# A change to a kernel

A Trainium2 kernel in raw Bass. Each change is traced through the code before it is run; then its result is given, and at the end why.

## The inputs

From the reference program:

~~~python
D_MODEL = 1024
BATCH = 1
SEQ = 256
DEPTH = 1
POOL_WIDTH = D_MODEL // 2
POOL_WINDOWS = (2, 4, 8, 16)
POOL_GROUPS = len(POOL_WINDOWS)
POOL_GC = POOL_WIDTH // POOL_GROUPS
HEAD_DIM = 64
ATTN_HEADS = (D_MODEL // 2) // HEAD_DIM
ATTN_WIDTH = ATTN_HEADS * HEAD_DIM
MOBA_BLOCK = 256
MOBA_TOPK = 3
QUERY_CHUNK = 64
ROPE_THETA = 500000.0
ROT_DIM = HEAD_DIM // 4
N_BRANCH = 2
IN_WIDTH = 2 * POOL_WIDTH + 4 * ATTN_WIDTH + N_BRANCH * D_MODEL
EPS = 1e-6
DEPTH_2 = 2
CHUNK = 64
Q_BLOCK = 128
N_HEADS_SB = 8
N_HEADS_DIFF = 4
N_HEADS_CHUNK = D_MODEL // HEAD_DIM
D_SB = N_HEADS_SB * HEAD_DIM
D_DIFF = N_HEADS_DIFF * 2 * HEAD_DIM
D_MIX = D_SB + D_DIFF
D_IN_EVEN = 3 * D_SB + 3 * D_DIFF
ROT_DIM_2 = HEAD_DIM // 4
LEFT_CHUNKS = 8
BAND = (LEFT_CHUNKS + 1) * CHUNK
REL_CLIP = 128
N_REL = 2 * REL_CLIP + 1
D_FF_DENSE = 2816
N_EXPERTS = 8
TOP_K = 2
D_FF_EXPERT = 3584
RMS_EPS = 1e-6
N_EVEN = (DEPTH_2 + 1) // 2
N_ODD = DEPTH_2 // 2
F32 = jnp.float32
DEPTH_3 = 2
def setup_inputs(seed=0):
    out = dict(first_inputs(seed))
    for name, value in second_inputs(seed + 1).items():
        if name != "x":
            out[name + "_2"] = value
    for name, value in third_inputs(seed + 2).items():
        if name != "x":
            out[name + "_3"] = value
    return out
def setup_inputs(seed=0):
    import zlib
    import numpy as np
    out = dict(_drawn_inputs(seed))
    spreads = {}
    factors = {'b_ada': 2.69,
     'ev_q_norm_2': 3.016,
     'od_attn_norm_2': 2.671,
     'od_q_norm_2': 3.609,
     'od_k_norm_2': 3.009,
     'nsa_pe_k_3': 64.0,
     'nsa_pe_v_3': 4.875,
     'norm_g_3': 3.029,
     'nsa_w_ck1_3': 4.294,
     'nsa_w_ck2_3': 4.076}
    for name, (base, spread) in spreads.items():
        noise = np.random.default_rng([zlib.crc32(name.encode()), seed]).standard_normal(out[name].shape)
        drawn = base * np.exp(spread * noise) if base else spread * noise
        out[name] = jnp.asarray(drawn.astype(out[name].dtype))
    for name, factor in factors.items():
        out[name] = (out[name] * factor).astype(out[name].dtype)
    return out
~~~

## The kernel

This version passes the check below. Parts that the changes do not touch are left out, as marked.

~~~python
from contextlib import ExitStack
import numpy as np
import concourse.bass as bass
from concourse import mybir
F32 = mybir.dt.float32
F32R = mybir.dt.float32r
BF16 = mybir.dt.bfloat16
I32 = mybir.dt.int32
ALU = mybir.AluOpType
ACT = mybir.ActivationFunctionType
AX = mybir.AxisListType
S = 256
# ... lines 13 to 83 left out
def build(nc, t):
    ctx = ExitStack()
    with ctx:
# ... lines 87 to 90 left out
        X = sb("X", [128, TT, D])
# ... lines 92 to 95 left out
        P = sb("P", [128, TT, 5120])
# ... lines 97 to 103 left out
        identb = sb("identb", [128, 128], BF16)
        UNSEEN = sb("UNSEEN", [128, 256])
        half = sb("half", [128, 2])
        mask_past = sb("mask_past", [128, 384], BF16)
        past01 = sb("past01", [128, 128])
        neg_tri = sb("neg_tri", [128, 128])
        neg_ones = sb("neg_ones", [128, 128])
        ones = sb("ones", [128, 128])
        scr = sb("scr", [128, 1920])
# ... lines 113 to 116 left out
        stat = sb("stat", [128, 64])
# ... lines 118 to 122 left out
        bank = [ctx.enter_context(nc.psum_tensor(f"bank{b}", [128, 512], F32)) for b in range(8)]
# ... lines 124 to 252 left out
        act_chain = sem("act_chain")
        turn_ready, turn_act, turn_dve = sem("turn_ready"), sem("turn_act"), sem("turn_dve")
        proj_act = sem("proj_act")
# ... lines 256 to 258 left out
        class Transposes:
# ... lines 260 to 268 left out
            def pe(self, pe, ready=lambda i: None, first=0, end=None):
                for i in range(first, self.n if end is None else end):
                    ready(i)
                    if i >= 4 and self.split:
                        pe.wait_ge(turn_dve, self.bd + i - 3)
                    elif i >= 4:
                        pe.wait_ge(turn_dve if i % 2 else turn_act, (self.bd if i % 2 else self.ba) + (i - 4) // 2 + 1)
                    for j, (src, _, _) in enumerate(self.items[2 * i:2 * i + 2]):
                        for tt in range(TT):
                            last = nc.tensor.transpose(self.at(i)[:, j * S + tt * 128:j * S + tt * 128 + 128],
                                                       src(tt), ident[:, :])
                    last.then_inc(turn_ready, 1)
            def act(self, act, first=0, end=None):
                for i in range(first, self.n if end is None else end, 1 if self.split else 2):
                    act.wait_ge(turn_ready, self.b + i + 1)
                    for j, (_, dest, scale) in enumerate(self.items[2 * i:2 * i + 2]):
                        last = nc.scalar.activation(dest[0] if self.split else dest, self.at(i)[:, j * S:j * S + S],
                                                    ACT.Copy, scale=1.0 if scale is None else scale)
                    last.then_inc(turn_act, 1)
            def dve(self, dve, first=0, end=None):
                for i in range(first if self.split else 1, self.n if end is None else end, 1 if self.split else 2):
                    if self.split:
                        dve.wait_ge(turn_act, self.ba + i + 1)
                    else:
                        dve.wait_ge(turn_ready, self.b + i + 1)
                    for j, (_, dest, scale) in enumerate(self.items[2 * i:2 * i + 2]):
                        src = self.at(i)[:, j * S:j * S + S]
                        if self.split:
                            last = nc.vector.scalar_tensor_tensor(out=dest[1], in0=src, scalar=1.0 if scale is None else scale,
                                                                  in1=dest[0].bitcast(F32), op0=ALU.mult, op1=ALU.subtract)
                        elif scale is None:
                            last = nc.vector.tensor_copy(dest, src)
                        else:
                            last = nc.vector.tensor_scalar(dest, src, scale, None, ALU.mult)
                    last.then_inc(turn_dve, 1)
            def at(self, i):
                return bank[self.banks[i % len(self.banks)]]
            def wait(self, eng):
                eng.wait_ge(turn_act, self.ba + self.na)
                if self.nd:
                    eng.wait_ge(turn_dve, self.bd + self.nd)
            def wait_tiles(self, eng, n):
                eng.wait_ge(turn_dve, self.bd + -(-n // 2))
        class HeadTransposes:
# ... lines 313 to 320 left out
            def pe(self, pe, first=0, end=None):
                for i in range(first, self.n if end is None else end):
                    key, srcs, _, _ = self.groups[i]
                    if i >= 4:
                        pe.wait_ge(turn_dve if i % 2 else turn_act, (self.bd if i % 2 else self.ba) + (i - 4) // 2 + 1)
                    for j, src in enumerate(srcs):
                        for tt in range(TT):
                            at_ = j * S + (1 - tt if key else tt) * 128
                            last = nc.tensor.transpose(bank[4 + i % 4][:, at_:at_ + 128], src(tt), ident[:, :])
                    last.then_inc(turn_ready, 1)
            def act(self, act, first=0, end=None):
                for i in range(first, self.n if end is None else end, 2):
                    key, _, dest, how = self.groups[i]
                    src = bank[4 + i % 4][:, :]
                    act.wait_ge(turn_ready, self.b + i + 1)
                    nc.scalar.activation(dest, src, ACT.Copy, scale=how).then_inc(turn_act, 1)
            def dve(self, dve, first=0, end=None):
                for i in range(first + 1, self.n if end is None else end, 2):
                    key, _, dest, how = self.groups[i]
                    src = bank[4 + i % 4][:, :]
                    dve.wait_ge(turn_ready, self.b + i + 1)
                    nc.vector.tensor_scalar(dest, src, how, None, ALU.mult).then_inc(turn_dve, 1)
            def wait(self, eng):
                eng.wait_ge(turn_act, self.ba + self.na)
                eng.wait_ge(turn_dve, self.bd + self.nd)
            def wait_queries(self, eng):
                eng.wait_ge(turn_act, self.ba + 2)
# ... lines 348 to 352 left out
        class Project:
# ... lines 354 to 357 left out
            def pe(self, pe, operand, beside={}, late=None, by_parts=0):
                steps = [(c, part) for part in range(2) for c in range(by_parts)]
                steps += [(c, part) for c in range(by_parts, len(self.jobs)) for part in range(len(self.jobs[c][0]))]
                for c, part in steps:
                    chunks, width, _, _ = self.jobs[c]
                    if part == 0 and c in beside:
                        beside[c]()
                    if part == 0 and c >= 2:
                        pe.wait_ge(proj_act, self.ba + c - 1)
                    n, k0, nk = chunks[part]
                    if (c, part) in beside:
                        beside[c, part]()
                    wt = take(pe, n)
                    order = [(tt, k) for tt in range(TT) for k in range(nk)]
                    if c == 0:
                        order = [(tt, k) for k in range(nk) for tt in range(TT)]
                    for tt, k in order:
                        if late and c == 0 and tt == 0 and k0 + k == 2:
                            late()
                        if c == 0 and tt == 0:
                            operand.wait_tiles(pe, k0 + k + 1)
                        last = three(bank[(2 * c + tt) % 4][:, 0:width], self.lhs(k0 + k, tt), wt, k,
                                     k0 + k == 0, k0 + k == KD - 1, check=True)
                    last.then_inc(consumed, 1)
            def act(self, act, beside={}, during={}):
                for c, (chunks, width, dest, func) in enumerate(self.jobs):
                    split_until(act, beyond(chunks[-1][0], SPLIT - 1))
                    if c in during:
                        during[c]()
                    used(act, chunks[-1][0])
                    for tt in range(TT):
                        last = nc.scalar.activation(dest(tt), bank[(2 * c + tt) % 4][:, 0:width], func,
                                                    scale=stat[:, self.scale + tt:self.scale + tt + 1]
                                                    if self.scale is not None else 1.0)
                    last.then_inc(proj_act, 1)
                    if c in beside:
                        beside[c]()
            def dve(self, dve, beside={}, during={}):
                for c, (chunks, _, _, _) in enumerate(self.jobs):
                    split_until(dve, beyond(chunks[-1][0], SPLIT - 1))
                    if c in during:
                        during[c]()
                    if c in beside:
                        dve.wait_ge(proj_act, self.ba + c + 1)
                        beside[c]()
            def wait(self, eng):
                eng.wait_ge(proj_act, self.ba + len(self.jobs))
# ... lines 405 to 437 left out
            def wait(self, eng):
                used(eng, self.chunks[-1][0])
        class Attention:
            def __init__(self, units, dv, bias, finish, pe_mask=None, bias_ready=None, fourth=E_COLS, spare_ready=None):
                self.spare_ready = spare_ready
                self.units, self.dv, self.bias, self.finish = units, dv, bias, finish
                self.pe_mask, self.bias_ready = pe_mask, bias_ready
# ... lines 445 to 451 left out
            def scores(self, pe, p):
                pair_ = (2 * p, 2 * p + 1)
                if p == 1 and self.spare_ready:
                    self.spare_ready(pe)
                if p >= 2:
                    pe.wait_ge(maxed, self.u + (2 * p if p > 2 else 2))
                if self.pe_mask:
                    for i in pair_:
                        nc.tensor.matmul(self.score_bank(i)[:, 0:384], identb[:, :], self.pe_mask[:, :], start=True, stop=False,
                                         skip_group_check=True)
                for t0, (a, n) in enumerate(((0, 128), (128, 256))):
                    for i in pair_:
                        q, k, _ = self.units[i]
                        last = nc.tensor.matmul(self.score_bank(i)[:, a:a + n], q[:, a:a + 128], k[:, 128 - 128 * t0:256],
                                                start=not self.pe_mask, stop=True, skip_group_check=True)
# ... lines 467 to 476 left out
            def weigh(self, pe, j):
# ... lines 478 to 481 left out
                v, p, o = self.units[j][2], PT[j % 2], slice(uu * self.dv, (uu + 1) * self.dv)
                nc.tensor.matmul(bank[g % 2 * 2][:, o], p[:, 0:128], v(0), start=True, stop=True,
                                 skip_group_check=True)
                nc.tensor.matmul(bank[g % 2 * 2 + 1][:, o], p[:, 128:256], v(1), start=True, stop=False,
                                 skip_group_check=True)
                nc.tensor.matmul(bank[g % 2 * 2 + 1][:, o], p[:, 256:384], v(0), start=False, stop=True,
                                 skip_group_check=True).then_inc(valued, 1)
            def pe(self, pe, early=None):
                N = len(self.units) // 2
                for p in range(N + 2):
                    if p < N:
                        self.scores(pe, p)
                    if early and p == N:
                        pe.wait_ge(maxed, self.u + 2 * N)
                        early()
                    for a in range(2):
                        if 1 <= p <= N:
                            self.turn(pe, 2 * (p - 1) + a)
                        if p >= 2:
                            self.weigh(pe, 2 * (p - 2) + a)
            def act(self, act):
                for i in range(len(self.units)):
                    g, uu = i // self.G, i % self.G
                    act.wait_ge(maxed, self.u + i + 1)
                    if uu == 0 and g >= 2:
                        act.wait_ge(grouped, self.g + g - 1)
                    for t0, (a, n) in enumerate(((0, 128), (128, 256))):
                        e = self.E[i % 4][:, a:a + n]
                        last = nc.scalar.activation(e, e, ACT.Exp, bias=nmax[:, i % 4, t0:t0 + 1], scale=-1.0,
                                                    accum_out=rs[:, g % 2, t0, uu:uu + 1])
                    last.then_inc(exped, 1)
            def highest(self, dve, i):
                if self.bias_ready:
                    self.bias_ready(dve, i)
# ... lines 516 to 518 left out
                for t0, (a, n) in enumerate(((0, 128), (128, 256))):
                    last = nc.vector.tensor_tensor_reduce(out=self.E[i % 4][:, a:a + n], in0=self.score_bank(i)[:, a:a + n],
                                                          in1=self.bias(i, t0), scale=1.0, scalar=3.0e38,
# ... lines 522 to 529 left out
            def dve(self, dve, early=None):
                N, G = len(self.units) // 2, self.G
                for p in range(N + 3):
                    for a in range(2):
                        if p < N:
                            self.highest(dve, 2 * p + a)
                    for a in range(2):
                        if 1 <= p <= N:
                            self.copy(dve, 2 * (p - 1) + a)
                    if early and p == N:
                        early()
                    if p >= 3 and (2 * (p - 3) + 1) % G == G - 1:
                        g = (2 * (p - 3) + 1) // G
                        dve.wait_ge(valued, self.u + (g + 1) * G)
                        link(dve, nc.vector.reciprocal(rr[:, :, 0:G], rs[:, g % 2, :, 0:G]))
                        self.finish(dve, g)
            def wait(self, eng):
                eng.wait_ge(grouped, self.g + len(self.units) // self.G)
# ... lines 548 to 555 left out
        def query_pairs(c0, n, first, scale):
            return [(pcols(c0, i), pair(QT, first // 2 + i), scale) for i in range(n // 2)]
        def key_pairs(c0, n, first):
            return [(pcols(c0, i), pair(KT, first // 2 + i), 1.0) for i in range(n // 2)]
        def head(h, first=0, key=None):
            rows = slice(64 * (h % 2), 64 * (h % 2) + 64)
            return QT[rows, first + h // 2, :], KT[rows, first + (h // 2 if key is None else key), :]
# ... lines 563 to 587 left out
        ADA_SUM = {(kind, h): P[:, i, 512 * h:512 * h + 512] for i, kind in enumerate(("scale", "shift")) for h in range(2)}
        ADA_GATE = QT[:, 4:8, :].rearrange("p k s -> p (k s)")
        ada_summed, gate_zero, gate_bias = sem("ada_summed"), sem("gate_zero"), sem("gate_bias")
        SCALE, SHIFT = stat[:, 8:16], stat[:, 16:24]
# ... lines 592 to 627 left out
        def masked(i, t0):
            return UNSEEN[:, 0:128 * (1 + t0)]
        def mask_number(n):
            def ready(dve, i):
                if i == 0:
                    dve.wait_ge(mask_set, n)
            return ready
        def values(c0, n):
            return lambda kt: P[:, kt, c0:c0 + n]
        A1 = Attention([(*head(h), values(2048 + 64 * h, 64)) for h in range(8)], 64, masked,
                       plain_finish(lambda: A1), bias_ready=mask_number(1), fourth=E_KEYS)
        roped2 = sem("roped2")
        T2 = Transposes(normed(("g_final", 0), X), split=True)
        P2 = Project([(c_in2[i], 512, pcol(in2_order[i], 512), ACT.Copy) for i in range(6)], xt, scale=2)
# ... lines 642 to 648 stand in the diff
        def diff_finish(dve, g):
            odd = rr[:, :, 0:4].rearrange("p t (h m) -> p t h m", m=2)[:, :, :, 1]
            link(dve, nc.vector.tensor_scalar(odd, odd, lam[:, 0:1], None, ALU.mult))
            for tt in range(TT):
                tmp = P[:, tt, 0:512].rearrange("p (u d) -> p u d", d=128)
                link(dve, nc.vector.tensor_tensor(tmp, A2.bank_of(g, tt), per_head(tt, 4, 128), ALU.mult))
                pair = P[:, tt, 0:512].rearrange("p (h m d) -> p h m d", m=2, d=128)
                last = nc.vector.tensor_tensor(O[:, tt, 512 + 256 * g:768 + 256 * g].rearrange("p (h d) -> p h d", d=128),
                                               pair[:, :, 0, :], pair[:, :, 1, :], ALU.add)
# ... lines 658 to 664 stand in the diff
        ffn_silu, ffn_mul, ffn_T, ffn_Th, ffn_Tl = (sem("ffn_" + x) for x in ("silu", "mul", "T", "Th", "Tl"))
        ht = lambda kt, tt: (HTH[:, kt, tt * 128:tt * 128 + 128], HTL[:, kt, tt * 128:tt * 128 + 128])
        DOWN = [OutProduct(c_down[f], ht) for f in range(NF)]
        HID = P[:, 0, 0:2048].rearrange("p (f t n) -> p f t n", f=2, t=TT)
        def gate_bank(f, tt):
# ... lines 670 to 674 left out
        P4 = Project([(c_in3[i], 512, pcol(512 * i, 512), ACT.Copy) for i in range(6)], xt, scale=0)
# ... lines 676 to 681 left out
        A4 = Attention([(*head(h), values(2048 + 64 * h, 64)) for h in range(16)], 64, rel_bias,
                       plain_finish(lambda: A4), bias_ready=rel_ready)
# ... lines 684 to 742 left out
        P6 = Project([(c_in4[0], 512, pcol(0, 512), ACT.Copy), (c_f, 16, lambda tt: FX[:, tt, :], ACT.Copy)]
                     + [(c_in4[i], 512, pcol(512 * i, 512), ACT.Copy) for i in range(1, 6)]
                     + [(c_z4[i], 512, pcol(3072 + 512 * i, 512), ACT.Silu) for i in range(2)], xt, scale=0)
# ... lines 746 to 762 left out
        A6 = Attention([(*head(h), values(2048 + 64 * h, 64)) for h in range(16)], 64, c_bias,
                       plain_finish(lambda: A6), pe_mask=mask_past, bias_ready=c_ready)
# ... lines 765 to 768 left out
        P7 = Project([(c_in5[i], 512, pcol(in5_order[i], 512), ACT.Copy) for i in range(5)]
                     + [(c_g5, 48, pcol(2560, 48), ACT.Sigmoid)]
                     + [(c_z5[i], 512, pcol(3072 + 512 * i, 512), ACT.Silu) for i in range(2)], xt, scale=0)
# ... lines 772 to 814 left out
        A7 = Attention([(*head(h, key=b * 4 + h // 4), values((1792, 2304)[b] + 64 * (h // 4), 64))
                              for b in range(2) for h in range(16)], 64, masked, nsa_finish, bias_ready=last_ready,
                       spare_ready=lambda pe: pe.wait_ge(q_o, 2))
# ... lines 818 to 826 left out
        def link_act(act, ins):
            counts["act"] += 1
            ins.then_inc(act_chain, 1)
            act.wait_ge(act_chain, counts["act"])
# ... lines 831 to 840 left out
        def accumulate(dve, n):
# ... lines 842 to 852 left out
            if last_:
                ins.then_inc(ada_summed, 1)
                dve.wait_ge(ada_summed, 2 * h + (1 if kind == "scale" else 2))
# ... lines 856 to 888 left out
        def roots(act, view):
            counts["act_root"] = counts.get("act_root", 0) + 1
            act.wait_ge(ss_ready, counts["act_root"])
            nc.scalar.activation(view, view, ACT.Sqrt).then_inc(ms_ready, 1)
        def rms(dve):
# ... lines 894 to 897 left out
            nc.vector.reciprocal(stat[:, 0:2], stat[:, 0:2]).then_inc(ss_ready, 1)
        def scaled(eng, kind="root"):
            eng.wait_ge(ms_ready, counts[kind])
        def rms_act(act, scratch):
            for tt in range(TT):
                counts["act_rms"] = counts.get("act_rms", 0) + 1
                act.wait_ge(x_ready, counts["act_rms"])
                nc.scalar.activation(scratch[:, tt, :], X[:, tt, :], ACT.Square,
                                     accum_out=stat[:, tt:tt + 1]).then_inc(squared, 1)
            roots(act, stat[:, 0:2])
        def square(act, tt, src, col0=0, to=1):
            nc.scalar.activation(P[:, to, tt * D:tt * D + D], src[:, tt, :], ACT.Square,
                                 accum_out=stat[:, col0 + tt:col0 + tt + 1]).then_inc(squared, 1)
# ... lines 911 to 916 left out
        def late_tiles(pe, seam, T):
            pe.wait_ge(x_half, 4 * seam + 3)
            return lambda: T.pe(pe, halves_ready(pe, seam), 2)
# ... lines 920 to 926 left out
        def add_to_x(dve, seam, last_part, T, before=lambda: None, beside=lambda: None, outs=lambda half, tt: bank[2 * tt + half]):
# ... lines 928 to 960 left out
        def head_sums(dve, c0):
# ... lines 962 to 969 left out
            nc.vector.tensor_scalar(stat[:, 16:48], stat[:, 16:48], 1.0 / DH, EPS, ALU.mult, ALU.add).then_inc(ss_ready, 1)
# ... lines 971 to 995 left out
        def gathered_hi(act, w):
            for j in range(2):
                act.wait_ge(m_x, w * 2 + (j + 1))
                for k in range(4):
                    last = nc.scalar.activation(XTH[:, 4 * j + k, 0:128], bank[1 + 2 * j][:, k * 128:k * 128 + 128], ACT.Copy,
                                                scale=col("od_ffn", 4 * j + k))
# ... lines 1002 to 1012 left out
        def gather(pe, w):
            pe.wait_ge(m_sel, w + 1)
            pe.wait_ge(o_copied, 2)
            for k in range(8):
                for tt in range(TT):
                    last = nc.tensor.matmul(bank[1 + 2 * (k // 4)][:, (k % 4) * 128:(k % 4) * 128 + 128],
                                            O[:, tt, k * 128:k * 128 + 128], MSEL[:, tt, :], start=tt == 0, stop=tt == 1,
                                            skip_group_check=True)
# ... lines 1021 to 1051 left out
        def _(sp):
# ... lines 1053 to 1091 left out
            load_expert(0, slice(0, 1))
# ... lines 1093 to 1105 left out
        def _(pool):
            for tile, value in ((ident, 0.0), (identb, 0.0), (UNSEEN, 0.0), (mask_past, 0.0),
                                (past01, 1.0), (neg_tri, -1.0), (neg_ones, -1.0), (ones, 1.0), (half, 0.0)):
# ... lines 1109 to 1114 left out
            select(identb[:, :], -1, 0, 1, ALU.not_equal, 1.0)
            for a in (0, 256):
                select(mask_past[:, a:a + 128], 1, 0, -1, ALU.is_gt, -BIG)
            select(past01[:, :], 1, 0, -1, ALU.is_gt, 0.0)
            select(neg_tri[:, :], -1, 0, 1, ALU.is_ge, 0.0)
# ... lines 1120 to 1136 left out
            for tt in range(TT):
                nc.gpsimd.tensor_scalar(X[:, tt, :], O[:, tt, :], stat[:, tt:tt + 1], None, ALU.mult).then_inc(x_done, 1)
            pool.wait_ge(x_done, 2)
            pool.wait_ge(rel_in, 64)
            for j in range(2):
                bias = P[:, j, 3072:5120].rearrange("p (h b n) -> p h b n", h=8, b=2)
                nc.gpsimd.tensor_tensor(bias[:, :, 0, :], UNSEEN[:, 0:128].unsqueeze(1).to_broadcast([128, 8, 128]),
                                        bias[:, :, 0, :], ALU.subtract).then_inc(rel_set, 1)
                nc.gpsimd.tensor_scalar(bias[:, :, 1, :], bias[:, :, 1, :], -1.0, None, ALU.mult).then_inc(rel_set, 1)
# ... lines 1146 to 1150 left out
            nc.gpsimd.memset(mask_past[:, :], 0.0).then_inc(const_set, 1)
            pool.wait_ge(const_set, 9)
            for a in (0, 128):
                select(mask_past[:, a:a + 128], -1, 0, 1, ALU.is_ge, BIG)
# ... lines 1155 to 1185 left out
            for tt in range(TT):
                nc.gpsimd.tensor_scalar(O[:, tt, :], O[:, tt, :], stat[:, tt:tt + 1], None, ALU.mult).then_inc(rows_scaled, 1)
# ... lines 1188 to 1238 left out
        def _(act):
# ... lines 1240 to 1249 left out
            def x_columns(i):
                act.wait_ge(turn_ready, T1.b + i + 1)
                for dest in (XTH, XT1) if i % 2 == 0 else (XTH,):
                    for k in range(2 * i, 2 * i + 2):
                        out = XTH[:, k, :] if dest is XTH else XT1[:, k // 4, k % 4, :]
                        last = nc.scalar.activation(out, bank[4 + i][:, k % 2 * S:k % 2 * S + S], ACT.Identity,
                                                    bias=SHIFT[:, k:k + 1], scale=SCALE[:, k:k + 1])
# ... lines 1257 to 1280 left out
            T2.act(act, 0, 2)
            act.wait_ge(x_half, 3)
            square(act, 0, X)
            T2.act(act, 2)
# ... lines 1285 to 1290 left out
            roots(act, stat[:, 0:4])
            act.dma_start(LAMS, t["small"][NSM:NSM + 256].partition_broadcast(128)).then_inc(lam_in, 16)
            scaled(act, "act_root")
            def tables():
                act.wait_ge(cs_ang, 1)
                link_act(act, nc.scalar.activation(cs2[:, 0, :], cs2[:, 0, :], ACT.Sin))
# ... lines 1297 to 1322 stand in the diff
            A2.act(act)
            TO2[0].act(act)
            split_until(act, c_out2[2][0] + 1)
            roots(act, stat[:, 8:16])
            with nc.allow_non_contiguous_dma(reason="eight columns"):
                act.dma_start(RW[:, :, :], t["od_router_2"][0].rearrange("(k p) e -> p k e", p=128)).then_inc(rw_in, 16)
# ... lines 1329 to 1332 left out
            roots(act, stat[:, 0:2])
            scaled(act, "act_root")
            act.wait_ge(zeros_sent, 16)
            for f, (c0, n) in enumerate(ff):
# ... lines 1337 to 1340 left out
                for tt in range(TT):
                    nc.scalar.activation(HID[:, f % 2, tt, 0:n], gate_bank(f, tt)[:, 0:n], ACT.Silu,
                                         scale=stat[:, tt:tt + 1]).then_inc(ffn_silu, 1)
# ... lines 1344 to 1351 left out
            roots(act, stat[:, 0:2])
            scaled(act, "act_root")
            P4.act(act, {2: lambda: roots(act, stat[:, 16:48]), 4: lambda: roots(act, stat[:, 16:48])})
# ... lines 1355 to 1367 left out
            roots(act, stat[:, 0:2])
            moe_hi(act, 0, [2])
            act.wait_ge(lg_exp, 1)
            nc.scalar.activation(MM[:, :, 2], MM[:, :, 2], ACT.Exp).then_inc(lg_exped, 1)
# ... lines 1372 to 1375 left out
            with act.Fori(0, tiles) as w:
# ... lines 1377 to 1400 left out
                nc.scalar.activation(MY[:, 0:512], bank[6][:, :], ACT.Copy, scale=MG).then_inc(m_ya, 1)
# ... lines 1402 to 1404 left out
            roots(act, stat[:, 0:2])
            scaled(act, "act_root")
            def forget():
                act.wait_ge(f_in, 1)
                link_act(act, nc.scalar.activation(FA, FX, ACT.Abs))
                link_act(act, nc.scalar.activation(FA, FA, ACT.Exp, scale=-1.0))
                nc.scalar.activation(FA, FA, ACT.Ln, bias=1.0).then_inc(f_ln, 1)
# ... lines 1412 to 1419 left out
            roots(act, stat[:, 0:2])
# ... lines 1421 to 1432 left out
            def weights_exp():
                for tt in range(TT):
                    act.wait_ge(q_m, tt + 1)
                    nc.scalar.activation(CS[tt], CS[tt], ACT.Exp).then_inc(q_e, 1)
# ... lines 1437 to 1449 left out
            nc.scalar.activation(stat[:, 60:61], ones[:, 0:1], ACT.Sqrt)
# ... lines 1451 to 1453 left out
            roots(act, stat[:, 0:2])
            scaled(act, "act_root")
            act.wait_ge(y_half, 3)
            nc.scalar.activation(X[:, 0, :], O[:, 0, :], ACT.Copy, scale=stat[:, 0:1]).then_inc(x_done, 1)
        @block.vector
        def _(dve):
# ... lines 1460 to 1467 left out
            for tt in range(TT):
                nc.vector.tensor_scalar(XN[:, tt, :], X[:, tt, :], stat[:, tt:tt + 1], None, ALU.mult).then_inc(xn_set, 1)
# ... lines 1470 to 1473 left out
            for h in range(2):
# ... lines 1475 to 1486 left out
                for i in range(2 * h, 2 * h + 2):
                    dve.wait_ge(turn_act, T1.ba + i + 1)
# ... lines 1489 to 1513 left out
            def angles():
                posf, ang, turns = stat[:, 48:50], cs2[:, 2, :], cs2[:, 3, :]
# ... lines 1516 to 1564 left out
            for i, (half_, tt) in enumerate(PARTS):
                if i < 3:
                    dve.wait_ge(out_ps, i + 1)
                else:
                    T2.dve(dve, 0, 2)
                    OUT1.wait(dve)
                at_h = slice(half_ * 512, half_ * 512 + 512)
# ... lines 1572 to 1574 left out
            T2.dve(dve, 2)
# ... lines 1576 to 1582 left out
            r1, r2 = stat[:, 0:2], stat[:, 2:4]
# ... lines 1584 to 1590 left out
            def lambdas():
                dve.wait_ge(lam_in, 16)
                for k in range(2):
                    last = nc.vector.tensor_tensor_reduce(out=scr[:, 64 * k:64 * k + 64], in0=LAMS[:, 128 * k:128 * k + 64],
                                                          in1=LAMS[:, 128 * k + 64:128 * k + 128], scale=1.0,
                                                          scalar=0.0, op0=ALU.mult, op1=ALU.add, accum_out=lam[:, 2 + k:3 + k])
                last.then_inc(lam_dot, 1)
            def first_sums():
                dve.wait_ge(x_done, 2)
                head_sums(dve, 1536)
            def scale_heads():
                dve.wait_ge(lam_exp, 1)
# ... lines 1603 to 1621 stand in the diff
            last.then_inc(st_done, 1)
            A2.dve(dve, lambda: TO2[0].dve(dve))
            A2.wait(dve)
            for tt in range(TT):
                last = nc.vector.tensor_tensor(P[:, tt, 0:512], O[:, tt, 512:1024], O[:, tt, 512:1024], ALU.mult)
            link(dve, last)
            for tt in range(TT):
                last = nc.vector.tensor_reduce(stat[:, 8 + 4 * tt:12 + 4 * tt],
                                               P[:, tt, 0:512].rearrange("p (h d) -> p h d", d=128), AX.X, ALU.add)
            link(dve, last)
            inverse_roots(dve, stat[:, 8:16], 128)
            link(dve, nc.vector.tensor_scalar(stat[:, 8:16], stat[:, 8:16], 1.0 - LAM_INIT, None, ALU.mult))
            for tt in range(TT):
                v = O[:, tt, 512:1024].rearrange("p (h d) -> p h d", d=128)
                last = nc.vector.tensor_tensor(v, v, stat[:, 8 + 4 * tt:12 + 4 * tt].unsqueeze(2).to_broadcast([128, 4, 128]),
# ... lines 1637 to 1648 left out
            for f, (c0, n) in enumerate(ff):
                split_until(dve, c_up[f][-1][0] + SPLIT)
                used(dve, c_up[f][-1][0])
                for tt in range(TT):
                    dve.wait_ge(ffn_silu, 2 * f + tt + 1)
                    v = HID[:, f % 2, tt, 0:n]
                    nc.vector.scalar_tensor_tensor(out=v, in0=up_bank(f, tt)[:, 0:n], scalar=stat[:, tt:tt + 1], in1=v,
# ... lines 1656 to 1676 left out
            nc.vector.memset(stat[:, 60:61], 0.0).then_inc(p_free, 1)
# ... lines 1678 to 1712 left out
            nc.vector.tensor_tensor(MM[:, :, 2], MM[:, :, 2], stat[:, 0:2], ALU.mult).then_inc(lg_exp, 1)
# ... lines 1714 to 1822 left out
            def blocks(i, groups):
                dve.wait_ge(c_T, i + 1)
                for g in groups:
# ... lines 1826 to 1828 left out
                    for h in range(2):
                        rows = slice(64 * h, 64 * h + 64)
# ... lines 1831 to 1868 left out
            def compressed_turned():
                dve.wait_ge(c_kT, 1)
                for a in range(2):
                    rows = slice(64 * a, 64 * a + 64)
# ... lines 1873 to 1875 left out
            def compressed_weights():
# ... lines 1877 to 1880 left out
                sums = [stat[:, 16 + 16 * tt:32 + 16 * tt] for tt in range(TT)]
# ... lines 1882 to 1930 left out
            nc.vector.tensor_scalar(X[:, 1, :], O[:, 1, :], stat[:, 1:2], None, ALU.mult).then_inc(out_set, 1)
        @block.tensor
        def _(pe):
# ... lines 1934 to 1937 left out
            def ada_columns(kind, h, out):
                pe.wait_ge(ada_summed, 2 * h + (1 if kind == "scale" else 2))
                for m in range(4):
                    last = nc.tensor.matmul(out[:, m:m + 1], ADA_SUM[kind, h][:, 128 * m:128 * m + 128], ones[:, 0:1],
                                            start=True, stop=True, skip_group_check=True)
# ... lines 1943 to 1948 left out
            ada_columns("scale", 0, bank[0])
            ada_columns("shift", 0, bank[1])
            def other_columns():
                T1.wait_tiles(pe, 4)
                ada_columns("scale", 1, bank[4])
                ada_columns("shift", 1, bank[5])
            def heads1():
                pe.wait_ge(roped1, 1)
                pe.wait_ge(proj_act, P1.ba + 2)
                TQ1.pe(pe)
            def differences():
                pe.wait_ge(band_in, 32)
                pe.wait_ge(proj_act, P1.ba + 4)
                TQ1.wait(pe)
                for g in range(4):
                    out = bank[4 + g // 2][:, 256 * (g % 2):256 * (g % 2) + 256]
                    nc.tensor.matmul(out, P[:, 0, g * 128:g * 128 + 128], BAND[:, g, 0:256], start=True, stop=False,
                                     skip_group_check=True)
                    last = nc.tensor.matmul(out[:, 128:256], P[:, 1, g * 128:g * 128 + 128], BAND[:, g, 256:384], start=False,
                                            stop=True, skip_group_check=True)
                last.then_inc(d_made, 1)
            def mixed_groups():
                pe.wait_ge(d_copied, 1)
                for tt in range(TT):
                    for g in range(4):
                        last = nc.tensor.matmul(bank[6 + tt][:, g * 128:g * 128 + 128],
                                                scr[:, 256 * g + 128 * tt:256 * g + 128 * tt + 128], GRP[:, g, :], start=True,
                                                stop=True, skip_group_check=True)
# ... lines 1977 to 1995 left out
            merged_ready = lambda i: pe.wait_ge(merged, 2 if i < 2 else 4)
            AUP1.pe(pe, closes=True, between={1: gate_rows_spread, 3: lambda: TM1.pe(pe, merged_ready, 0, 2)})
            pe.wait_ge(gate_set, 2)
            OUT1.pe(pe, operand=TM1, closes=True, between=early_tiles(pe, 0, T2), late=lambda: TM1.pe(pe, merged_ready, 2))
            def heads2():
# ... lines 2001 to 2045 stand in the diff
                pe.wait_ge(o2, 1)
                TO2[1].pe(pe)
            OUT2[0].pe(pe, last_=False, late=other_half2)
            TO2[1].wait(pe)
            OUT2[1].pe(pe, first=False, closes=True, between=early_tiles(pe, 1, T3))
            late3 = late_tiles(pe, 1, T3)
# ... lines 2052 to 2081 left out
            P4.pe(pe, T4, late=late_tiles(pe, 2, T4))
# ... lines 2083 to 2090 left out
            late5 = late_tiles(pe, 3, T5)
            pe.wait_ge(r_lo, 1)
            for kt in range(KD):
# ... lines 2094 to 2096 left out
                for j, (r, x) in enumerate(((RH, XTH), (RL, XTH), (RH, XTL))):
                    last = nc.tensor.matmul(bank[0][0:NEXP, 0:S], r[:, kt, :], x[:, kt, :], start=kt == 0 and j == 0,
                                            stop=kt == KD - 1 and j == 2, skip_group_check=True)
# ... lines 2100 to 2106 left out
            nc.tensor.matmul(bank[2][:, 0:8], past01[:, :], MASK[:, 0, :], start=True, stop=True, skip_group_check=True)
            nc.tensor.matmul(bank[2][:, 8:16], ones[:, :], MASK[:, 0, :], start=True, stop=False, skip_group_check=True)
            nc.tensor.matmul(bank[2][:, 8:16], past01[:, :], MASK[:, 1, :], start=False, stop=True,
                             skip_group_check=True).then_inc(pos_ps, 1)
# ... lines 2111 to 2178 left out
            late6 = late_tiles(pe, 4, T6)
            def forget_sums():
                pe.wait_ge(f_log, 1)
                FL = lambda tt: FX[:, tt, :]
                nc.tensor.matmul(bank[4][0:16, 0:128], FL(0), past01[:, :], start=True, stop=False, skip_group_check=True)
                nc.tensor.matmul(bank[4][0:16, 0:128], FL(0), ident[:, :], start=False, stop=True, skip_group_check=True)
                nc.tensor.matmul(bank[4][0:16, 128:256], FL(0), ones[:, :], start=True, stop=False, skip_group_check=True)
                nc.tensor.matmul(bank[4][0:16, 128:256], FL(1), past01[:, :], start=False, stop=False, skip_group_check=True)
                nc.tensor.matmul(bank[4][0:16, 128:256], FL(1), ident[:, :], start=False, stop=True,
                                 skip_group_check=True).then_inc(f_c, 1)
            def queries6():
                pe.wait_ge(f_cc, 1)
                pe.wait_ge(proj_act, P6.ba + 3)
                TQ6.pe(pe, 0, 4)
            def keys6():
                pe.wait_ge(proj_act, P6.ba + 5)
# ... lines 2195 to 2203 left out
            late7 = late_tiles(pe, 5, T7)
# ... lines 2205 to 2222 left out
            def turn_hidden(i):
                pe.wait_ge(c_s, i + 1)
                pe.wait_ge(turn_dve if i else turn_act, TQ7.bd + 2 if i else TQ7.ba + 2)
# ... lines 2226 to 2228 left out
            def second_layer(i):
                pe.wait_ge(c_hTh, i + 1)
                wt = take(pe, c_ck2[i])
                for k in range(2):
                    for part in wt:
                        last = nc.tensor.matmul(bank[6 + i][:, 256:256 + DH], CHT[i][:, k * 128:k * 128 + 128],
                                                part[:, k, :].bitcast(F32), start=k == 0 and part is wt[0],
                                                stop=k == 1 and part is wt[1], skip_group_check=True)
# ... lines 2237 to 2245 left out
            def compressed_scores():
# ... lines 2247 to 2249 left out
                for tt in range(TT):
                    out = bank[4 + tt][:, :].rearrange("p (q r g c) -> p r g q c", q=2, r=2, g=4)
                    for g in range(4):
                        for r in range(2):
                            last = nc.tensor.matmul(out[:, r, g], QT[:, 2 * g + r, tt * 128:tt * 128 + 128], KCT[:, g, :, :],
                                                    start=True, stop=True, skip_group_check=True)
# ... lines 2256 to 2271 left out
            for tt in range(TT):
                pe.wait_ge(proj_act, P7.ba + 7 + tt)
                for r in range(4):
                    last = nc.tensor.matmul(bank[2 * tt + r // 2][:, 256 * (r % 2):256 * (r % 2) + 256],
                                            CPT[tt][:, r * 128:r * 128 + 128], VCB, start=True, stop=True, skip_group_check=True)
# ... lines 2277 to 2307 left out
~~~

## The check

Each version is built for the chip and then run in the instruction-level simulator with its race detector on. The run must end, and the outputs must be finite and agree with the reference within bounds. A version can fail by a data race, a semaphore race, a deadlock, NaN or inf, wrong values, a read of memory that it has not written, or a refusal by the build. The simulator fills memory that was never written with NaN and refuses most reads of bytes that still belong to an earlier tile. The race detector takes semaphore waits and drains, with what follows from them, as order. Queue order serves between TensorE's matmuls and transposes, except in the row-tile case below; on another engine it does not order a compute instruction's write after an earlier compute instruction's read, whatever the distance. It also counts as data races, when nothing orders them, two engines on one PSUM bank and 32-partition quadrant, reads included; two matmuls from different row tiles of one tiling mode into one bank and quadrant; and two Pool instructions in which different Q7 cores both read or both write the same 16 partitions, the cores being counted from each operand's start partition. A wait on an engine's compute instruction covers its earlier compute instructions. Most reads of SBUF or PSUM bytes last written under another tensor's name are refused, padding included.

## Change 1, to the kernel above

~~~diff
--- before.py
+++ after.py
@@ -642,7 +642,8 @@
         TS2 = HeadTransposes(query_pairs(0, 4, 0, 0.125), key_pairs(512, 4, 0))
         TD2 = HeadTransposes(query_pairs(1536, 4, 4, -0.125), key_pairs(2048, 4, 4))
         st_z, st_ln, st_sp, st_r, st_w, st_v, st_done = (sem("st_" + x) for x in ("z", "ln", "sp", "r", "w", "v", "done"))
-        ST_BANK = [bank[b] for b in (0, 1, 4, 5, 6, 7, 2, 3)]
+        ST_BANK = [bank[b] for b in (4, 5, 6, 7, 0, 1, 2, 3)]
+        FIRST, LAST_HEADS = range(6), range(6, 8)
         ST_E = [scr[:, 384 * i:384 * i + 384] for i in range(5)] + [O[:, 0, 512:896], O[:, 1, 512:896], O[:, 0, 0:384]]
         lam_dot, lam_exp = sem("lam_dot"), sem("lam_exp")
         cs_ang, cs_set = sem("cs_ang"), sem("cs_set")
@@ -658,7 +659,7 @@
             last.then_inc(grouped, 1)
             dve.wait_ge(grouped, A2.g + g + 1)
         A2 = Attention([(*head(u, first=4), values(2560 + 128 * (u // 2), 128)) for u in range(8)], 128,
-                       masked, diff_finish, bias_ready=mask_number(2))
+                       masked, diff_finish, bias_ready=mask_number(2), spare_ready=lambda pe: pe.wait_ge(st_done, 1))
         o2 = sem("o2")
         TO2, OUT2 = halves_out(c_out2)
         T3 = Transposes(normed(("ev_ffn", 0), X), split=True)
@@ -1297,26 +1298,33 @@
                 nc.scalar.activation(cs2[:, 1, :], cs2[:, 1, :], ACT.Sin).then_inc(cs_set, 1)
                 act.wait_ge(lam_dot, 1)
                 nc.scalar.activation(lam[:, 2:4], lam[:, 2:4], ACT.Exp).then_inc(lam_exp, 1)
-            P2.act(act, {1: tables, 2: lambda: roots(act, stat[:, 16:48]), 4: lambda: TS2.act(act)},
-                   {5: lambda: TD2.act(act)})
             written = {}
             def st_write(key, ins):
                 counts["act"] += 1
                 written[key] = counts["act"]
                 ins.then_inc(act_chain, 1)
-            for i in range(9):
-                if i < 8:
+            def log_weights(heads):
+                for i in heads:
                     act.wait_ge(st_z, i + 1)
                     st_write(("abs", i), nc.scalar.activation(ST_E[i], ST_BANK[i][:, 0:384], ACT.Abs))
-                if i >= 1:
-                    act.wait_ge(act_chain, written["abs", i - 1])
-                    st_write(("exp", i - 1), nc.scalar.activation(ST_E[i - 1], ST_E[i - 1], ACT.Exp, scale=-1.0))
-            for i in range(8):
-                act.wait_ge(act_chain, written["exp", i])
-                nc.scalar.activation(ST_E[i], ST_E[i], ACT.Ln, bias=1.0).then_inc(st_ln, 1)
+                    if i > heads[0]:
+                        act.wait_ge(act_chain, written["abs", i - 1])
+                        st_write(("exp", i - 1), nc.scalar.activation(ST_E[i - 1], ST_E[i - 1], ACT.Exp, scale=-1.0))
+                act.wait_ge(act_chain, written["abs", heads[-1]])
+                st_write(("exp", heads[-1]), nc.scalar.activation(ST_E[heads[-1]], ST_E[heads[-1]], ACT.Exp, scale=-1.0))
+                for i in heads:
+                    act.wait_ge(act_chain, written["exp", i])
+                    nc.scalar.activation(ST_E[i], ST_E[i], ACT.Ln, bias=1.0).then_inc(st_ln, 1)
+            def first_logs():
+                act.wait_ge(roped2, 1)
+                log_weights(FIRST)
+            P2.act(act, {1: tables, 2: lambda: roots(act, stat[:, 16:48]), 4: first_logs},
+                   {4: lambda: TS2.act(act)})
+            log_weights(LAST_HEADS)
             for i in range(8):
                 act.wait_ge(st_r, i + 1)
                 nc.scalar.activation(ST_E[i], ST_BANK[i][:, 0:384], ACT.Exp).then_inc(st_w, 1)
+            TD2.act(act)
             act.wait_ge(zeros_set, 1)
             act.dma_start(rows.rearrange("(w p) n -> p w n", p=128),
                           ZEROS.unsqueeze(1).to_broadcast([128, TILE_MAX + 1, D])).then_inc(zeros_sent, 16)
@@ -1603,19 +1611,20 @@
                 link(dve, nc.vector.tensor_tensor(lam[:, 0:1], lam[:, 3:4], lam[:, 2:3], ALU.subtract))
                 link(dve, nc.vector.tensor_scalar(lam[:, 0:1], lam[:, 0:1], -LAM_INIT, None, ALU.add))
                 head_norm(dve, 1536, [(0, 8, "ev_q"), (8, 8, "ev_k")])
-            def rotate_queries():
+            def rotate_heads():
                 dve.wait_ge(cs_set, 1)
                 rope(dve, P[:, :, 1536:2048], cos2, sin2, 8, TT)
-            def rotate_keys():
                 rope(dve, P[:, :, 2048:2560], cos2, sin2, 8, TT)
                 dve.sem_inc(roped2, 1)
-                TS2.dve(dve)
-            P2.dve(dve, {0: lambdas, 1: first_sums, 2: scale_heads, 3: rotate_queries, 4: rotate_keys},
-                   {5: lambda: TD2.dve(dve)})
-            for i in range(8):
-                dve.wait_ge(st_ln, i + 1)
-                nc.vector.scalar_tensor_tensor(out=ST_E[i], in0=ST_BANK[i][:, 0:384], scalar=0.0, in1=ST_E[i],
-                                               op0=ALU.max, op1=ALU.add).then_inc(st_sp, 1)
+            def soft_sums(heads):
+                for i in heads:
+                    dve.wait_ge(st_ln, i + 1)
+                    nc.vector.scalar_tensor_tensor(out=ST_E[i], in0=ST_BANK[i][:, 0:384], scalar=0.0, in1=ST_E[i],
+                                                   op0=ALU.max, op1=ALU.add).then_inc(st_sp, 1)
+            P2.dve(dve, {0: lambdas, 1: first_sums, 2: scale_heads, 3: rotate_heads, 4: lambda: soft_sums(FIRST)},
+                   {4: lambda: TS2.dve(dve)})
+            soft_sums(LAST_HEADS)
+            TD2.dve(dve)
             dve.wait_ge(st_v, 8)
             for tt in range(TT):
                 last = nc.vector.tensor_copy(O[:, tt, 0:512], bank[tt][:, :])
@@ -2001,45 +2010,47 @@
                 pe.wait_ge(proj_act, P2.ba + 4)
                 T2.wait(pe)
                 TS2.pe(pe)
-            def heads2_rotated():
-                pe.wait_ge(roped2, 1)
+            def stick_scores(heads):
+                for i0 in heads[::2]:
+                    for i in (i0, i0 + 1):
+                        nc.tensor.matmul(ST_BANK[i][:, 0:384], identb[:, :], mask_past[:, :], start=True, stop=False,
+                                         skip_group_check=True)
+                    for a in (0, 1):
+                        for i in (i0, i0 + 1):
+                            (q, k), z = head(i), ST_BANK[i]
+                            if a == 0:
+                                nc.tensor.matmul(z[:, 0:256], k[:, 128:256], q, start=False, stop=True, skip_group_check=True)
+                            else:
+                                nc.tensor.matmul(z[:, 256:384], k[:, 0:128], q[:, 128:256], start=False, stop=True,
+                                                 skip_group_check=True).then_inc(st_z, 1)
+            def first_sticks():
                 TS2.wait(pe)
-                TD2.pe(pe)
-            P2.pe(pe, T2, {5: heads2, (5, 1): heads2_rotated}, late_tiles(pe, 0, T2))
-            pe.wait_ge(proj_act, P2.ba + 5)
-            for i0 in range(0, 8, 2):
-                if i0 in (2, 6):
-                    (TD2 if i0 == 2 else P2).wait(pe)
-                for i in (i0, i0 + 1):
-                    nc.tensor.matmul(ST_BANK[i][:, 0:384], identb[:, :], mask_past[:, :], start=True, stop=False,
-                                     skip_group_check=True)
-                for a in (0, 1):
-                    for i in (i0, i0 + 1):
-                        (q, k), z = head(i), ST_BANK[i]
-                        if a == 0:
-                            nc.tensor.matmul(z[:, 0:256], k[:, 128:256], q, start=False, stop=True, skip_group_check=True)
-                        else:
-                            nc.tensor.matmul(z[:, 256:384], k[:, 0:128], q[:, 128:256], start=False, stop=True,
-                                             skip_group_check=True).then_inc(st_z, 1)
-            for i in range(11):
-                if i < 8:
-                    pe.wait_ge(st_sp, i + 1)
-                    r, e = ST_BANK[i], ST_E[i]
-                    nc.tensor.matmul(r[:, 0:256], neg_tri[:, :], e[:, 0:256], start=False, stop=False, skip_group_check=True)
-                    nc.tensor.matmul(r[:, 128:256], neg_ones[:, :], e[:, 256:384], start=False, stop=True,
-                                     skip_group_check=True)
-                    nc.tensor.matmul(r[:, 256:384], neg_tri[:, :], e[:, 256:384], start=False, stop=True,
-                                     skip_group_check=True).then_inc(st_r, 1)
-                if i >= 3:
-                    j = i - 3
-                    pe.wait_ge(st_w, max(j + 1, 2))
-                    p, o = ST_E[j], slice(j * 64, j * 64 + 64)
-                    v = values(1024 + 64 * j, 64)
-                    nc.tensor.matmul(bank[0][:, o], p[:, 0:128], v(0), start=True, stop=True, skip_group_check=True)
-                    nc.tensor.matmul(bank[1][:, o], p[:, 128:256], v(0), start=True, stop=False, skip_group_check=True)
-                    nc.tensor.matmul(bank[1][:, o], p[:, 256:384], v(1), start=False, stop=True,
-                                     skip_group_check=True).then_inc(st_v, 1)
-            pe.wait_ge(st_done, 1)
+                stick_scores(range(4))
+                pe.wait_ge(proj_act, P2.ba + 5)
+                stick_scores(range(4, 6))
+            P2.pe(pe, T2, {(4, 1): heads2, 5: first_sticks}, late_tiles(pe, 0, T2))
+            P2.wait(pe)
+            stick_scores(LAST_HEADS)
+            for i in range(8):
+                pe.wait_ge(st_sp, i + 1)
+                r, e = ST_BANK[i], ST_E[i]
+                nc.tensor.matmul(r[:, 0:256], neg_tri[:, :], e[:, 0:256], start=False, stop=False, skip_group_check=True)
+                nc.tensor.matmul(r[:, 128:256], neg_ones[:, :], e[:, 256:384], start=False, stop=True,
+                                 skip_group_check=True)
+                nc.tensor.matmul(r[:, 256:384], neg_tri[:, :], e[:, 256:384], start=False, stop=True,
+                                 skip_group_check=True).then_inc(st_r, 1)
+            for j in range(8):
+                pe.wait_ge(st_w, max(j + 1, 6))
+                p, o = ST_E[j], slice(j * 64, j * 64 + 64)
+                v = values(1024 + 64 * j, 64)
+                nc.tensor.matmul(bank[0][:, o], p[:, 0:128], v(0), start=True, stop=True, skip_group_check=True)
+                nc.tensor.matmul(bank[1][:, o], p[:, 128:256], v(0), start=True, stop=False, skip_group_check=True)
+                nc.tensor.matmul(bank[1][:, o], p[:, 256:384], v(1), start=False, stop=True,
+                                 skip_group_check=True).then_inc(st_v, 1)
+                if j == 1:
+                    pe.wait_ge(roped2, 1)
+                    TD2.pe(pe)
+            TD2.wait(pe)
             A2.pe(pe, lambda: TO2[0].pe(pe))
             TO2[0].wait(pe)
             def other_half2():
~~~

### Trace

1. The diff, hunk by hunk.
   - `ST_BANK` becomes banks 4,5,6,7,0,1,2,3; `FIRST` is heads 0–5 and `LAST_HEADS` is 6–7.
   - A2 gains `spare_ready`, a PE wait on `st_done`.
   - ACT: abs/exp/ln become `log_weights(heads)`. Heads 0–5 run beside job 4, TS2 moves to `during` 4, and TD2 follows the eight weight exps.
   - DVE: both ropes run beside job 3. Soft sums 0–5 run beside job 4, TS2 is in `during` 4, and TD2 follows soft sums 6–7.
   - PE: `heads2` moves to (4,1) and `first_sticks` to job 5. The r loop and the value loop are split, TD2 sits at j == 1, and `st_done` leaves the front of A2.

2. P2 banks come from `bank[(2 * c + tt) % 4]`: job 4 uses 0,1 and job 5 uses 2,3. Do heads 4,5 (banks 0,1) collide with job 4? `first_sticks` places `pe.wait_ge(proj_act, P2.ba + 5)` before `stick_scores(range(4, 6))`, so ACT has finished reading job 4. Job 5 then writes only 2,3. Heads 6,7 (banks 2,3) come after `P2.wait(pe)`, which is ba+6.

3. Banks 4–7 for heads 0–3: TS2 has two query and two key groups, so four tiles on `bank[4 + i % 4]`. ACT takes 0 and 2, DVE takes 1 and 3. `TS2.wait(pe)` precedes the scores. The TS2 transposes fall between the two parts of job 4, but job 4's open groups are in 0,1, so no accumulation bits are cleared.

4. TS2's input: `heads2` keeps `proj_act >= P2.ba + 4`, the same four jobs as before, and `T2.wait(pe)`. At (4,1) PE has already issued part 0 of job 4, and ACT can finish job 3 without it. Satisfiable.

5. Is there a cycle around job 4?
   - ACT c=4: `TS2.act` needs PE's `heads2`, then `used` needs job 4 part 1, both already reachable. Job 4's output follows (ba+5), then `first_logs`.
   - `first_logs` waits on `roped2`, which DVE raises beside job 3 and so needs ba+4 and `cs_set`. ACT set `cs_set` beside job 1.
   - It then waits for st_z 1..6. PE gives those before any job 5 weight, needing DVE's `TS2.dve` (during 4, ahead of DVE's st_ln waits) and ba+5.
   - DVE's `soft_sums(FIRST)` needs st_ln 1..6 from ACT.
   - Job 5's weight splits by ACT and DVE may come after these, but nothing in `first_logs` needs job 5. `split_until` is left out; the printed arguments request chunks ahead of PE as before.
   No cycle appears.

6. The earlier rope: is P 2048:2560 ready beside job 3? `scale_heads`, beside job 2, already normalises both sets with `head_norm(dve, 1536, [(0, 8, "ev_q"), (8, 8, "ev_k")])`. Both are therefore projected and scaled on the same engine before `rotate_heads`.

7. ST_E bytes: `scr` is 1920 = 5 × 384, heads 5 and 6 use O columns 512:896, and head 7 uses O 0:384. ACT now writes those of heads 0–5 during P2. Could DVE's rope scratch still be live in `scr`? `act.wait_ge(roped2, 1)` comes first, and afterwards DVE's printed work is TS2 and the sums. The body of `rope` is left out, though its `roped2` signal already published results to PE.
   O has another reader: Pool's `X[:, tt, :]` from `O[:, tt, :]`, which increments `x_done`. `first_sums` waits for x_done 2 beside job 1, ahead of `roped2` on DVE. The overwrite of O[:,0,512:896] is thereby ordered after Pool's read.

8. `log_weights` by hand, FIRST: abs 0; abs 1, wait abs 0, exp 0; abs 2, wait abs 1, exp 1; through abs 5, exp 4; then wait abs 5, exp 5; then ln 0..5, each after its exp's act_chain value. LAST: abs 6; abs 7, exp 6; exp 7; ln 6, ln 7. Counts come from `counts["act"]` in issue order, after `tables`. st_ln reaches 6, then 8. st_z order matches: the a == 1 trip increments once per head, 0..7. `heads[::2]` gives 0,2; then 4; then 6. Every name is defined before `P2.act` calls it.

9. Accumulation: each r matmul uses `start=False` and needs its bank's bits on columns 0:384 as the mask matmul left them. Between head 4's scores and its r matmuls, banks 0,1 see no start=True, since job 5 is in 2,3. Banks 4–7 see TD2 only after every r. The sums survive.

10. Values: j=0 writes banks 0,1, which are heads 4,5. `max(j + 1, 6)` waits for st_w 6, so exps 0..5 have read 4–7,0,1. Trips j=6 and 7 wait for 7 and 8. ACT's exps 6,7 meanwhile read only banks 2,3. DVE's reads finished before st_sp 8, which PE passed in the r loop. The old bound 2 matched banks 0,1 as heads 0,1, so the constant was moved consistently.

11. TD2 at j == 1: banks 4–7 are free by st_w 6, and `roped2` is waited on. ACT reaches `TD2.act` after exps 0..7, which need only st_r 8, already issued. DVE reaches `TD2.dve` after sums 6,7, then waits for st_v 8. PE's j=2..7 do not wait on TD2, so no loop closes. Turn counters stay in construction order: TS2, TD2, then later users. TD2 writes QT/KT slots for heads from 4 onward in its own range, not operands still read by sticks.

12. The removed `pe.wait_ge(st_done, 1)`: DVE copies banks 0,1 to O while A2 begins. What may A2 p=0 touch? `TD2.wait(pe)` guards banks 4–7 and the QT/KT operands; `P2.wait` covers the values at 2560. `score_bank` is left out. The waits `2 * p if p > 2 else 2` fit pair 0 and pair 2 sharing banks, with pair 1 alone on spare ones, the same place where A7 puts its wait. Now p=1 waits for st_done before its scores, and turns and value matmuls (banks 0–3) come later still. On SBUF, DVE writes A2's E only after st_v 8, when PE has finished reading ST_E; ACT follows `maxed`.

13. Row tiles: heads i and i+1 use rows 0–63 and 64–127, but in different banks (4/5, 6/7, 0/1, 2/3). The other matmuls there take all 128 rows. The Trainium skill's PSUM page counts only different row tiles of one mode in one bank and quadrant; no such pair arises.

14. Weighing: no certain fault was found. The riskiest access is A2's first score pair beside DVE's copies out of banks 0,1. It is closed by `TD2.wait(pe)` for 4–7 and by the `spare_ready` wait before pair 1, subject to the unseen `score_bank`. A second residue is the hidden scratch of `rope`, closed by `roped2`. The version is expected to pass.

Verdict before the run: it passes the check (chance of passing: 86 in 100).

### Result

The version passed the check. It also gave the right result on a Trainium2 chip.

## Why change 1 passed

A near version failed with a data race:

~~~text
RaceCondition: Single-core race (core 0)
WRITE(scr) without proper synchronization with prior op WRITE(scr) which is Activation instruction #153, but this WRITE is only synchronized with Activation instructions through #152.
Prior Instruction I-1401 : ACT Activation wait:S[st_z]>=1 out=[dt.float32@scr_set:[[1920, 128], [1, 384]]] in=[dt.float32@bank4_set:[[512, 128], [1, 384]], 0, 1, 0] func=ActivationFunctionType.Abs  update:S[act_chain]++1
Current Instruction I-3268 : DVE TensorTensor wait:S[proj_act]>=15 out=[dt.float32@scr_set:[[1920, 128], [1, 64]]] in=[dt.float32@P_set+2048:[[10240, 128], [64, 8], [1, 8]], dt.float32@cs2_set:[[64, 128], [0, 8], [1, 8]]] op=AluOpType.mult 
~~~

From that version to this one:

~~~diff
--- before.py
+++ after.py
@@ -1316,5 +1316,8 @@
                     act.wait_ge(act_chain, written["exp", i])
                     nc.scalar.activation(ST_E[i], ST_E[i], ACT.Ln, bias=1.0).then_inc(st_ln, 1)
-            P2.act(act, {1: tables, 2: lambda: roots(act, stat[:, 16:48]), 4: lambda: log_weights(FIRST)},
+            def first_logs():
+                act.wait_ge(roped2, 1)
+                log_weights(FIRST)
+            P2.act(act, {1: tables, 2: lambda: roots(act, stat[:, 16:48]), 4: first_logs},
                    {4: lambda: TS2.act(act)})
             log_weights(LAST_HEADS)
@@ -1609,7 +1612,9 @@
                 link(dve, nc.vector.tensor_scalar(lam[:, 0:1], lam[:, 0:1], -LAM_INIT, None, ALU.add))
                 head_norm(dve, 1536, [(0, 8, "ev_q"), (8, 8, "ev_k")])
-            def rotate_queries():
+            def rotate_heads():
                 dve.wait_ge(cs_set, 1)
                 rope(dve, P[:, :, 1536:2048], cos2, sin2, 8, TT)
+                rope(dve, P[:, :, 2048:2560], cos2, sin2, 8, TT)
+                dve.sem_inc(roped2, 1)
             def soft_sums(heads):
                 for i in heads:
@@ -1617,10 +1622,5 @@
                     nc.vector.scalar_tensor_tensor(out=ST_E[i], in0=ST_BANK[i][:, 0:384], scalar=0.0, in1=ST_E[i],
                                                    op0=ALU.max, op1=ALU.add).then_inc(st_sp, 1)
-            def rotate_keys():
-                rope(dve, P[:, :, 2048:2560], cos2, sin2, 8, TT)
-                dve.sem_inc(roped2, 1)
-                dve.wait_ge(roped2, 1)
-                soft_sums(FIRST)
-            P2.dve(dve, {0: lambdas, 1: first_sums, 2: scale_heads, 3: rotate_queries, 4: rotate_keys},
+            P2.dve(dve, {0: lambdas, 1: first_sums, 2: scale_heads, 3: rotate_heads, 4: lambda: soft_sums(FIRST)},
                    {4: lambda: TS2.dve(dve)})
             soft_sums(LAST_HEADS)
~~~

The easiest break is in `scr`. `ST_E[0]` to `ST_E[4]` are views of it, and the run shows the DVE rotation writing it too. Job 4's `beside` on ACT now starts the Abs writes while projection still runs. `first_logs` opens with `act.wait_ge(roped2, 1)`. DVE raises `roped2` in `rotate_heads`, beside job 3, after both `rope` calls, so rotation is over before the first Abs.

The near version called `log_weights(FIRST)` with no such wait and rotated the keys beside job 4. I-1401 is the Abs from `bank4` (head 0) into `scr`. I-3268 is a rotation multiply with input `P_set+2048`, output `scr`, under `proj_act`>=15. That wait is met by job 4's last projection copy, Activation #152; the Abs is #153. Both engines could therefore write `scr` together.

Before the change PE supplied the order: `heads2_rotated` waited on `roped2` before any stick score, so no `st_z` could come earlier.

The rule, from the check's description: semaphore waits and drains, with what follows from them, give order. The message shows the wait ending one instruction short. The near version's fate on a chip: not run.

The trace in hindsight. The forecast was right. Step 7 decided it: it asked whether rope scratch was still live in `scr` and closed this with `act.wait_ge(roped2, 1)`, the line the near version lacked. Step 14 ranked A2's first pair above it; the run shows `scr` was the place that did break.

Step 11 is false in "slots for heads from 4 onward": `first=4` gives slots 4–7, serving all eight A2 heads, and the sticks read slots 0–3. Its conclusion stands.

Step 12's bank layout rested on the left-out `score_bank`, step 7 on the left-out `rope` body, and step 5 on the left-out `split_until`. The pass settles these for the simulator: no race at A2's start, none in `scr`, no cycle. The chip run gave the right result.

To carry over. When work on one engine is moved earlier, beside another engine's stage, list every scratch view it writes and find the wait proving that the other engine's last use of that scratch is done. A wait met by the instruction just before the new write does not cover that write.
